# A change to a kernel

A Trainium2 kernel in raw Bass. Each change is traced through the code before it is run; then its result is given, and at the end why.

## The inputs

From the reference program:

~~~python
D_MODEL = 1024
BATCH = 1
SEQ = 512
DEPTH = 2
HEAD_DIM = 64
N_ATTN_HEADS = 8
ATTN_WIDTH = N_ATTN_HEADS * HEAD_DIM
DILATED_PATTERNS = ((128, 1), (512, 4), (2048, 16))
ROPE_THETA = 10000.0
NEG_INF = -1e30
N_DELTA_HEADS = 4
DELTA_DK = 128
DELTA_DV = 128
DELTA_K_WIDTH = N_DELTA_HEADS * DELTA_DK
DELTA_V_WIDTH = N_DELTA_HEADS * DELTA_DV
DELTA_CONV = 4
DELTA_CHUNK = 64
MIX_WIDTH = ATTN_WIDTH + DELTA_V_WIDTH
IN_COLS = 3 * ATTN_WIDTH + 2 * DELTA_K_WIDTH + 2 * DELTA_V_WIDTH + 2 * N_DELTA_HEADS
D_FF = 2816
FFN_CONV = 3
EPS = 1e-6
CHUNK = 64
POOL_WIDTH = D_MODEL // 2
POOL_WINDOWS = (2, 4, 8, 16)
N_POOL_GROUPS = len(POOL_WINDOWS)
POOL_GROUP = POOL_WIDTH // N_POOL_GROUPS
ATTN_WIDTH_2 = D_MODEL - POOL_WIDTH
N_HEADS = ATTN_WIDTH_2 // HEAD_DIM
ROPE_DIM = HEAD_DIM // 4
ROPE_THETA_2 = 500000.0
IDX_HEADS = 8
IDX_DIM = 64
IDX_ROPE_DIM = IDX_DIM // 4
TOPK_MAX = 256
Q_BLOCK = 64
D_FF_2 = 4 * D_MODEL
IN_WIDTH = sum(SPLITS)
def setup_inputs(seed=0):
    out = dict(first_inputs(seed))
    for name, value in second_inputs(seed + 1).items():
        if name != "x":
            out[name + "_2"] = value
    return out
def setup_inputs(seed=0):
    import zlib
    import numpy as np
    out = dict(_drawn_inputs(seed))
    spreads = {}
    factors = {'ffn_conv_b': 3.306,
     'g_pre_mix_2': 3.429,
     'pool_scale_2': 4.934,
     'g_post_mix_2': 4.716,
     'g_pre_ffn_2': 4.478,
     'g_post_ffn_2': 5.022}
    for name, (base, spread) in spreads.items():
        noise = np.random.default_rng([zlib.crc32(name.encode()), seed]).standard_normal(out[name].shape)
        drawn = base * np.exp(spread * noise) if base else spread * noise
        out[name] = __import__('jax').numpy.asarray(drawn.astype(out[name].dtype))
    for name, factor in factors.items():
        out[name] = (out[name] * factor).astype(out[name].dtype)
    return out
~~~

## The kernel

This version passes the check below. Parts that the changes do not touch are left out, as marked.

~~~python
from contextlib import ExitStack
import math
import numpy as np
import concourse.bass as bass
from concourse import mybir
F32 = mybir.dt.float32
F32R = mybir.dt.float32r
I32 = mybir.dt.int32
ALU = mybir.AluOpType
ACT = mybir.ActivationFunctionType
AX_X = mybir.AxisListType.X
P = 128
S = 512
# ... lines 14 to 22 left out
HN = 4
# ... lines 24 to 154 left out
class Signal:
    def __init__(self, ctx, nc, name, per, credit=0):
        self.sem = ctx.enter_context(nc.semaphore(name))
# ... lines 158 to 163 left out
def build(nc, d):
    ctx = ExitStack()
    with ctx:
        def sb(name, shape, dt, c=ctx):
            return c.enter_context(nc.sbuf_tensor(name, shape, dt))
        def signal(name, first, second, credit=0):
            return Signal(ctx, nc, name, (first, second), credit)
# ... lines 171 to 191 left out
            hidH1 = sb("hidH1", [P, NJ, S], F32R, share)
            hidL1 = sb("hidL1", [P, NJ, S], F32R, share)
        with ExitStack() as share:
            qT1 = sb("qT1", [P, 4, S], F32, share)
            kT1 = sb("kT1", [P, 4, S], F32, share)
            v1 = sb("v1", [P, NT, S], F32, share)
            dq = sb("dq", [P, HN, S], F32, share)
            dk = sb("dk", [P, HN, S], F32, share)
            dv = sb("dv", [P, HN, S], F32, share)
            kdec = sb("kdec", [P, NT, HN, P], F32, share)
            qkT = sb("qkT", [P, NT, HN, P], F32, share)
            zT = sb("zT", [P, HN, S], F32, share)
            eb = [sb(f"eb{i}", [P, HN, P], F32, share) for i in range(2)]
            ab = [sb(f"ab{i}", [P, HN, P], F32, share) for i in range(2)]
            xb = [sb(f"xb{i}", [P, HN, P], F32, share) for i in range(2)]
            xtb = [sb(f"xtb{i}", [P, HN, P], F32, share) for i in range(2)]
            mb = [sb(f"mb{i}", [P, HN, P], F32, share) for i in range(2)]
            vn = sb("vn", [P, HN, P], F32, share)
            state = sb("state", [P, HN, P], F32, share)
            gv = sb("gv", [P, 324], F32, share)
            sc1 = sb("sc1", [P, 2, S], F32, share)
            pt1 = sb("pt1", [P, 2, S], F32, share)
            st1 = sb("st1", [P, 17], F32, share)
        with ExitStack() as share:
            mT2 = sb("mT2", [P, KD, S], F32, share)
            hidH2 = sb("hidH2", [P, HCH, S], F32R, share)
            hidL2 = sb("hidL2", [P, HCH, S], F32R, share)
            relu = sb("relu", [P, 2, S], F32, share)
            sq_sum2 = sb("sq_sum2", [P, S], F32, share)
        with ExitStack() as share:
            qT2 = sb("qT2", [P, 4, S], F32, share)
            kT2 = sb("kT2", [P, 4, S], F32, share)
            v2 = sb("v2", [P, NT, S], F32, share)
            iqT = sb("iqT", [P, 4, S], F32, share)
            ikT = sb("ikT", [P, S], F32, share)
            bias2 = sb("bias2", [P, 10 * P], F32, share)
            ir = sb("ir", [P, 2, S], F32, share)
            pu = sb("pu", [P, 2, S], F32, share)
            turn2 = sb("turn2_in", [P, 2, S], F32, share)
            pdH = sb("pdH", [P, 4, S], F32R, share)
            pdL = sb("pdL", [P, 4, S], F32R, share)
            iw = sb("iw", [P, NT, 8], F32, share)
            top8 = sb("top8", [P, 3, 8], F32, share)
            sc2 = sb("sc2", [P, 2, S], F32, share)
            pt2 = sb("pt2", [P, 2, S], F32, share)
            ao2 = sb("ao2", [P, 2, P], F32, share)
            st2 = sb("st2", [P, 17], F32, share)
            rope_r2 = sb("rope_r2", [P, 2, S], F32, share)
        bank = [ctx.enter_context(nc.psum_tensor(f"bank{i}", [P, S], F32)) for i in range(8)]
        ACC = bank[0:2]
        STAT = bank[2]
        DB = bank[0:3]
# ... lines 244 to 249 stand in the diff
        def prm(w, name, a, b):
            o = (PA2 if w.b else PA1)[name][0]
            return par[:, o + a:o + b]
        def prmd(w, name, i):
            return par[:, bass.ds(i + (PA2 if w.b else PA1)[name][0], 1)]
        loaded = [signal(f"loaded{s}", 16 * U1 // 2, 16 * U2 // 2) for s in range(2)]
        w_hi = signal("w_hi", U1, U2, 2)
        w_lo = signal("w_lo", U1, U2, 2)
        unit_done = signal("unit_done", U1, U2, 2)
        acc_free = [signal(f"acc_free{b}", GROUPS[0] // 2, (GROUPS[1] + 1 - b) // 2, 1) for b in range(2)]
        piece_ready = signal("piece_ready", *PIECES)
        piece_hi = signal("piece_hi", *PIECES)
        piece_lo = signal("piece_lo", *PIECES, 2)
        sq_ready = signal("sq_ready", 44, 32)
        sq_used = signal("sq_used", 44, 32, 2)
        sq_summed = signal("sq_summed", 2, 2)
        norm_root = signal("norm_root", 2, 2)
        norm_inv = signal("norm_inv", 2, 2)
        norm_spread = signal("norm_spread", 2, 2)
        rstd_ready = signal("rstd_ready", 2, 2)
        out_root = signal("out_root", 2, 2)
        out_inv = signal("out_inv", 2, 2)
        out_spread = signal("out_spread", 2, 2)
        x_ready = signal("x_ready", 2 * KD, 2 * KD, KD)
        h_high = signal("h_high", 2 * KD, 2 * KD)
        h_low = signal("h_low", 2 * KD, 2 * KD)
        acc_scaled = signal("acc_scaled", 12 + 2 * NJ, 0)
        par_loaded = signal("par_loaded", 16, 16)
        par_in = signal("par_in", 1, 1)
        gw_hi = signal("gw_hi", 1, 1)
        gw_lo = signal("gw_lo", 1, 1)
        gates_raw = signal("gates_raw", 1, 1)
        gates_copied = signal("gates_copied", 1, 1)
        gates_done = signal("gates_done", 1, 1)
        turned = signal("turned", 12, 17)
        turn_done = signal("turn_done", 12, 17, 2)
        sc_done = signal("sc_done", 32, 32)
        sc_read = signal("sc_read", 32, 32, 2)
        nmax = signal("nmax", 32, 32)
        prob = signal("prob", 32, 32)
        pt_done = signal("pt_done", 32, 32)
        pt_copied = signal("pt_copied", 32, 32)
        pv_done = signal("pv_done", 32, 32)
        oa_read = signal("oa_read", 32, 32)
        tro_done = signal("tro_done", 16, 16)
        conv_in = signal("conv_in", 12, 0)
        dn_act = signal("dn_act", 12, 0)
        l2_copied = signal("l2_copied", 8, 0)
        l2_rstd = signal("l2_rstd", 2, 0)
        l2_done = signal("l2_done", 2, 0)
        dn_root = signal("dn_root", 1, 0)
        dn_inv = signal("dn_inv", 1, 0)
        dn_rstd = signal("dn_rstd", 4, 0)
        z_ready = signal("z_ready", 4, 0)
        gate_a = signal("gate_a", 1, 0)
        gate_b = signal("gate_b", 1, 0)
        g_ready = signal("g_ready", 1, 0)
        kd_in = signal("kd_in", 1, 0)
        kd_out = signal("kd_out", 1, 0)
        state_zero = signal("state_zero", 1, 0)
        d_done = signal("d_done", EVENTS, 0)
        d_free = [signal(f"d_free{b}", len(range(b, EVENTS, 3)), 0) for b in range(3)]
        gr_exp = signal("gr_exp", 4, 0)
        e_in = signal("e_in", 4, 0)
        e_ready = signal("e_ready", 4, 0)
        qdec_ready = signal("qdec_ready", 4, 0)
        xt_ready = signal("xt_ready", 4, 0)
        lt_ready = signal("lt_ready", 20, 0)
        glu_in = signal("glu_in", 2 * NJ, 0)
        gelu_done = signal("gelu_done", NJ, 0)
        ix_done = signal("ix_done", 0, 32)
        ix_relu = signal("ix_relu", 0, 32)
        ix_used = signal("ix_used", 0, 32, 2)
        pool_done = signal("pool_done", 0, 4)
        cos_done = signal("cos_done", 0, 13)
        rope_scaled = signal("rope_scaled", 0, 1)
        const_in = ctx.enter_context(nc.semaphore("const_in"))
        const_rest = ctx.enter_context(nc.semaphore("const_rest"))
        x_in = [ctx.enter_context(nc.semaphore(f"x_in{q}")) for q in range(4)]
        pos_in = ctx.enter_context(nc.semaphore("pos_in"))
# ... lines 330 to 335 stand in the diff
            return sq[:, 0, :].rearrange("p (h c) -> p h c", c=P) if c % 2 else state[:, :, :]
        def per_head(ap, n=P):
            return ap.unsqueeze(2).broadcast_to([P, HN, n])
        def over_heads(ap, h=HN):
            return ap.unsqueeze(1).broadcast_to([P, h, ap.shape[-1]])
        def gcol(a, b=None):
            return gv[:, a:a + 16 if b is None else b]
        BA, XA, AX, E1, EBV, SP_, BETA, G_, SM, KDI, KD_, EG, GLB, BG, EA = (
            0, 32, 48, 64, 80, 96, 112, 128, 144, 208, 224, 240, 256, 288, 304)
        def tile4(a, t):
            return gv[:, a + 4 * t:a + 4 * t + 4]
        ao1 = rstd[:, 0:2 * P].rearrange("p (m c) -> p m c", c=P)
        ATT = ((qT1, kT1, v1, sc1, pt1, ao1, st1, 0, N_ATT1), (qT2, kT2, v2, sc2, pt2, ao2, st2, 4, N_ATT2))
        MX, NMX, SUM, RS = 0, 4, 8, 12
        def bias_of(b, i):
            if b == 0:
                return cst("count", S - P * (i + 1), S)
            o = P * (i * (i + 1) // 2)
            return bias2[:, o:o + P * (i + 1)]
        def att_step(n):
            return n // 2 % 4, n // 8, n % 2
        def att_place(w, i, dst):
            f0 = ATT[w.b][7]
            return dst[:, f0:f0 + 4, i * P:i * P + P]
        def xconv(c):
            return xb[c % 2][:, :, :].rearrange("p h c -> p (h c)")
        def turn_src(b, j):
            if b == 0:
                return mb[j % 2][:, :, :].rearrange("p h c -> p (h c)")
            return turn2[:, j % 2, :]
        def turn_dst(b, j):
            if b == 0:
                return (qT1, kT1)[j // 4][:, j % 4, :]
            if j == 0:
                return ikT[:, :]
            return (iqT, qT2, kT2)[(j - 1) // 4][:, (j - 1) % 4, :]
        def l2_stat(i):
            return (kdec, qkT)[i][:, :, :, :]
        DSTAT = bank[3:7]
        def rope_r(b):
            if b == 0:
                return [ab[m][:, :, :].rearrange("p h c -> p (h c)") for m in range(2)]
            return [rope_r2[:, m, :] for m in range(2)]
        def pre_weight(w, half, k):
            return prm(w, "preff", k, k + 1) if half else par_next[:, k:k + 1]
        def angles(i):
            return kdec[:, i, :, :].rearrange("p h c -> p (h c)")
        posi = qkT[:, 0, :, :].rearrange("p h c -> p (h c)").bitcast(I32)
        def gates_place(b):
            return pu[0:8, 0, :] if b else eb[0][0:8, :, :].rearrange("p h c -> p (h c)")
        def turn_of(b, u):
            if b == 0:
# ... lines 388 to 394 left out
        block = ctx.enter_context(nc.Block())
        @block.sync
        def _(sp):
# ... lines 398 to 425 left out
        def _(pool):
# ... lines 427 to 445 left out
            def level(w, t, l):
                pool.tensor_tensor(eb[t % 2][:, :, :], ab[t % 2][:, :, :],
# ... lines 448 to 522 left out
        def _(act):
# ... lines 524 to 545 left out
            def norm(w, half):
# ... lines 547 to 555 left out
                act.activation(root[:, 0, 0:NT], STAT[:, 0:NT], ACT.Sqrt, bias=cst("eps"),
# ... lines 557 to 562 left out
                act.activation(rstd[:, :], STAT[:, :], ACT.Copy).then_inc(rstd_ready.sem, 1)
# ... lines 564 to 571 left out
            def attention(w, n):
                q, k, v, sc, pt, ao, st, _, _ = ATT[w.b]
# ... lines 574 to 613 left out
            for L in range(LAYERS):
# ... lines 615 to 651 left out
                for kind, a, k in ORDER:
# ... lines 653 to 664 left out
                    elif kind == "pre":
                        for t in (2 * a, 2 * a + 1):
# ... lines 667 to 670 left out
                            if k == 0:
                                act.activation(xtb[t % 2][:, :, :], heads(DB[e % 3][:, :]), ACT.Exp).then_inc(gr_exp.sem, 1)
                                act.wait_ge(e_in.sem, e_in.at(w, t + 1))
                                act.activation(eb[t % 2][:, :, :], eb[t % 2][:, :, :], ACT.Exp).then_inc(e_ready.sem, 1)
# ... lines 675 to 693 left out
                act.activation(root[:, 0, :], TRO[:, 0:4 * NT], ACT.Sqrt, bias=cst("eps"),
# ... lines 695 to 784 left out
        def _(dve):
# ... lines 786 to 827 left out
            def copy_gates(w):
                dve.wait_ge(gates_raw.sem, gates_raw.at(w, 1))
                dve.tensor_tensor(gates_place(w.b), TRO[0:8, :], rstd[0:8, :], ALU.mult).then_inc(gates_copied.sem, 1)
# ... lines 831 to 861 left out
            def attention(w, n):
                q, k, v, sc, pt, ao, st, _, n0 = ATT[w.b]
# ... lines 864 to 886 left out
                if n % 8 == 2 and n >= 10:
# ... lines 888 to 890 left out
                    dve.tensor_copy(piece[:, f % 2, :], TRO[:, :]).then_inc(piece_ready.sem, 1)
# ... lines 892 to 937 left out
            def delta_pre(w, t, k):
                e = ev_pre(t, k)
                psum, free = heads(DB[e % 3][:, :]), d_free[e % 3].sem
                E, A, X, XT = (r[t % 2][:, :, :] for r in (eb, ab, xb, xtb))
# ... lines 942 to 967 left out
                    dve.tensor_tensor(XT, XT, psum, ALU.subtract).then_inc(free, 1)
                elif k == 19:
                    dve.tensor_tensor(kdec[:, t, :, :], psum, per_head(tile4(KD_, t)), ALU.mult)
                    dve.tensor_tensor(A, psum, per_head(tile4(BG, t)), ALU.mult)
                    dve.drain().then_inc(free, 1)
                elif k == 20:
                    dve.tensor_tensor(E, psum, per_head(tile4(BETA, t)), ALU.mult).then_inc(free, 1)
            def delta_scan(w, c, j):
                t, p0 = c // 2, c % 2 * CH
                e = ev_scan(c, j)
                if j == 0:
                    dve.wait_ge(d_done.sem, d_done.at(w, e + 1))
                    dve.tensor_tensor(vn[p0:p0 + CH, :, :], dv[p0:p0 + CH, :, t * P:t * P + P],
                                      DB[e % 3][p0:p0 + CH, :].rearrange("p (h c) -> p h c", c=P),
                                      ALU.subtract).then_inc(d_free[e % 3].sem, 1)
                elif j == 1:
                    dve.drain()
                    dve.wait_ge(d_done.sem, d_done.at(w, e + 1))
                    for h in range(HN):
                        a = GLB + 16 * (c % 2) + 4 * t + h
                        dve.scalar_tensor_tensor(state_of(c + 1)[:, h, :], state_of(c)[:, h, :], gv[:, a:a + 1],
                                                 DB[e % 3][:, h * P:h * P + P], ALU.mult, ALU.add)
                    dve.drain().then_inc(d_free[e % 3].sem, 1)
            def delta_out(w, h):
                dve.wait_ge(dn_rstd.sem, dn_rstd.at(w, h + 1))
                dve.wait_ge(z_ready.sem, z_ready.at(w, h + 1))
                new_piece(w, N_DN1 + h)
                dve.scalar_tensor_tensor(piece[:, h % 2, :], dq[:, h, :], prm(w, "dnorm", 0, 1),
                                         DSTAT[h][:, :], ALU.mult, ALU.mult)
                dve.drain()
                dve.tensor_tensor(piece[:, h % 2, :], piece[:, h % 2, :], zT[:, h, :],
                                  ALU.mult).then_inc(piece_ready.sem, 1)
            def rope_arguments():
                R, N, T, A = (angles(i) for i in (2, 1, 0, 3))
                dve.wait_ge(pos_in, 16)
                dve.tensor_copy(T, posi)
                dve.drain()
                dve.tensor_scalar(T, T, cst("invf"), None, ALU.mult)
                dve.drain()
                dve.tensor_scalar(N, T, 1.0 / (2 * math.pi), None, ALU.mult)
                dve.drain()
                dve.tensor_scalar(N, N, 12582912.0, None, ALU.add)
                dve.drain()
                dve.tensor_scalar(N, N, -12582912.0, None, ALU.add)
                dve.drain()
                for part in TWO_PI:
                    dve.scalar_tensor_tensor(T, N, -part, T, ALU.mult, ALU.add)
                    dve.drain()
                dve.tensor_scalar(R, T, PI_BELOW, -PI_BELOW, ALU.min, ALU.max)
                dve.drain()
                dve.tensor_scalar(A, R, -1.0, None, ALU.mult)
# ... lines 1019 to 1024 stand in the diff
            for L in range(LAYERS):
                w = Where(0, L)
                dve.memset(state[:, :, :], 0.0).then_inc(state_zero.sem, 1)
                dve.wait_ge(const_rest, 16)
                norm_scales(w)
                for u in range(28):
                    if 15 <= u < 23:
                        c = u - 15
                        dve.wait_ge(sq_used.sem, sq_used.at(w, 8 + c + 1))
                        dve.tensor_copy(l2_stat(c // 4)[:, c % 4, :, :], heads(STAT[:, :])).then_inc(l2_copied.sem, 1)
                    if 12 <= u < 24:
                        unit_scaled(w, u, ACC[u % 2][:, :], acc_scaled.sem)
                    elif u >= 24:
                        unit_scaled(w, u, zT[:, u - 24, :], acc_free[u % 2].sem)
                    if 1 <= u <= 12:
                        turn_finish(w, u - 1)
                    if u == 1 and L == 0:
                        rope_arguments()
                    if u == 3:
                        copy_gates(w)
                    if 12 <= u < 24:
                        convolve(w, u - 12)
                    if u == 5:
                        delta_gates(w)
                    if u == 7:
                        delta_gates_end(w)
                for i in range(2):
                    tile = (dq, dk)[i][:, :, :]
                    dve.wait_ge(l2_rstd.sem, l2_rstd.at(w, i + 1))
                    dve.tensor_tensor(tile, tile, l2_stat(i).rearrange("p t h c -> p t (h c)"),
                                      ALU.mult).then_inc(l2_done.sem, 1)
                dve.drain()
                for kind, a, k in ORDER:
                    if kind == "att":
                        attention(w, a)
                    elif kind == "small":
                        delta_small(w)
                    elif kind == "pre":
                        delta_pre(w, 2 * a, k)
                        delta_pre(w, 2 * a + 1, k)
                    else:
                        delta_scan(w, a, k)
                dve.wait_ge(dn_root.sem, dn_root.at(w, 1))
                dve.reciprocal(root[:, 1, :], root[:, 0, :]).then_inc(dn_inv.sem, 1)
                for h in range(HN):
                    delta_out(w, h)
                sum_output(w, 0)
                residual(w, 0, "post", (w, 1))
                dve.wait_ge(rstd_ready.sem, rstd_ready.at(w, 2))
                with dve.Fori(0, NJ // 2) as i:
                    for q in range(2):
# ... lines 1076 to 1142 left out
                other = sc2[:, (g + 1) % 2, 0:win]
                dve.tensor_tensor(other, src[:, 0:win], cst("icnt", 0, win), ALU.mult)
                new_piece(w, N_PD2 + g)
                dve.scalar_tensor_tensor(piece[:, g % 2, :], src, 1.0 / win, u, ALU.mult, ALU.subtract)
                dve.drain()
                dve.tensor_tensor(piece[:, g % 2, 0:win], other, u[:, 0:win], ALU.subtract)
                dve.drain().then_inc(piece_ready.sem, 1)
            for L in range(LAYERS):
                w = Where(1, L)
                dve.wait_ge(rope_ready, 1)
                norm_scales(w)
                for u in range(21):
                    if u == 0:
                        copy_gates(w)
                    if u == 2:
                        gate_scale(w)
                    for y in IX_AT.get(u + 1, ()):
                        index_score(w, y)
                    j = turn_of(1, u)
                    if j is not None:
                        turn_finish(w, j)
                    else:
                        pool_window(w, u - POOL_U)
                    for rounds in TOP_AT.get(u, ()):
                        top_round(rounds)
                for g in range(4):
                    a = 21 + g
                    dve.wait_ge(pool_done.sem, pool_done.at(w, g + 1))
                    new_piece(w, N_PY2 + g)
                    dve.tensor_scalar(piece[:, g % 2, :], ACC[a % 2][:, :], prm(w, "pscale", g, g + 1), None,
                                      ALU.mult).then_inc(acc_free[a % 2].sem, 1)
                    dve.drain().then_inc(piece_ready.sem, 1)
                for n in range(SLOTS):
                    attention(w, n)
                    if n in TOP_STEPS:
                        top_round(TOP_STEPS[n])
                sum_output(w, 0)
                residual(w, 0, "post", (w, 1))
                dve.wait_ge(rstd_ready.sem, rstd_ready.at(w, 2))
                for c in range(FCHUNKS):
                    with dve.Fori(0, HCH // 2) as i:
                        for s in range(2):
                            bk = (33 + s) % 2
                            dve.wait_ge(unit_done.sem, unit_done.at(w, i * 2 + 30 + 32 * c + s + 1))
                            dve.wait_ge(piece_hi.sem, piece_hi.at(w, i * 2 + N_HID2 + HCH * c + s - 1))
                            dve.scalar_tensor_tensor(relu[:, s, :], ACC[bk][:, :], 0.0, rstd[:, :], ALU.max,
                                                     ALU.mult).then_inc(acc_free[bk].sem, 1)
                def add_chunk(k):
                    bk = (49 + k) % 2
                    dve.wait_ge(unit_done.sem, unit_done.at(w, 46 + 32 * (FCHUNKS - 1) + 2 * k + 2))
                    dve.tensor_tensor(mT2[:, k, :], mT2[:, k, :], ACC[bk][:, :], ALU.add).then_inc(acc_free[bk].sem, 1)
                sum_output(w, 1, add_chunk)
# ... lines 1195 to 1200 stand in the diff
                     between=(), whole=(0, 0)):
                pe.wait_ge(w_lo.sem, w_lo.at(w, 2 * i2 + s + 1))
                if first:
                    pe.wait_ge(acc_free[bk].sem, acc_free[bk].at(w, a2))
                for k in range(tiles):
                    if pieces is not None:
                        n = whole[1] if whole[0] <= k < whole[1] else k + 1
                        pe.wait_ge(piece_lo.sem, piece_lo.at(w, pieces + n))
                    c = (w0 + k) * P
                    for j, (wt, rhs) in enumerate(((wH, rhs_hi(k)), (wL, rhs_hi(k)), (wH, rhs_lo(k)))):
                        mm = pe.matmul(ACC[bk][:, :], wt[:, s, c:c + P], rhs, start=first and k == 0 and j == 0,
                                       stop=last and k == tiles - 1 and j == 2)
                    for n, small in enumerate(between):
                        if k == n + tiles - 1 - len(between):
                            small()
                if done is None:
                    return mm
                mm.then_inc(unit_done.sem, 1)
            def h_hi(k):
                return hH[:, k, :]
            def h_lo(k):
                return hL[:, k, :]
            def token_sums(out, squares, **group):
                for t in range(NT):
                    mm = pe.matmul(out(t), squares[:, t * P:t * P + P], cst("ones", 0, 1), **group)
                return mm
            def add_token_sums(bank_, squares, first, last):
                for t in range(NT):
                    mm = pe.matmul(bank_[:, t:t + 1], squares[:, t * P:t * P + P], cst("ones", 0, 1),
                                   start=first and t == 0, stop=last and t == NT - 1)
                return mm
            def spread_tokens(bank_, inv):
                for t in range(NT):
                    mm = pe.matmul(bank_[:, t * P:t * P + P], inv[:, t:t + 1].broadcast_to([P, P]), ident,
                                   start=True, stop=True)
                return mm
            def first_pair(w, i2, banks, a2, half):
                r0 = SQ_NORM[w.b][half]
                for s in range(2):
                    pe.wait_ge(w_lo.sem, w_lo.at(w, 2 * i2 + s + 1))
                    pe.wait_ge(acc_free[banks[s]].sem, acc_free[banks[s]].at(w, a2[s]))
                for k in range(KD):
                    c = k * P
                    pe.wait_ge(h_high.sem, h_high.at(w, KD * half + k + 1))
                    for s in range(2):
                        for j, wt in enumerate((wH, wL)):
                            pe.matmul(ACC[banks[s]][:, :], wt[:, s, c:c + P], hH[:, k, :], start=k == 0 and j == 0,
                                      stop=False)
                    pe.wait_ge(sq_ready.sem, sq_ready.at(w, r0 + k + 1))
                    add_token_sums(STAT, sq[:, k % 2, :], k == 0, k == KD - 1).then_inc(sq_used.sem, 1)
                for s in range(2):
                    for k in range(KD):
# ... lines 1253 to 1259 left out
            def norm_scale(w, half):
                pe.wait_ge(norm_inv.sem, norm_inv.at(w, half + 1))
                spread_tokens(STAT, rtok).then_inc(norm_spread.sem, 1)
            def output_sum(w, half):
# ... lines 1264 to 1270 left out
                keep_warm(WARM, 10)
            def l2_sum(w, c):
# ... lines 1273 to 1277 left out
                pe.matmul(STAT[:, :], cst("ones"), sq[:, c % 2, :], start=True, stop=True).then_inc(sq_used.sem, 1)
# ... lines 1279 to 1298 left out
            def narrow(w):
                pe.wait_ge(gw_lo.sem, gw_lo.at(w, 1))
                for k in range(KD):
                    for j, (a, g) in enumerate(((hH, gwH), (hH, gwL), (hL, gwH))):
                        mm = pe.matmul(TRO[0:8, :], g[:, k * 8:k * 8 + 8], a[:, k, :],
# ... lines 1304 to 1309 left out
            def keep_warm(free, n):
                for _ in range(n):
                    pe.matmul(free[:, 0:P], cst("ones"), ident, start=True, stop=True)
            def attention(w, n):
                q, k, v, sc, pt, ao, st, _, n0 = ATT[w.b]
# ... lines 1315 to 1334 left out
                    pe.wait_ge(pt_copied.sem, pt_copied.at(w, m + 1))
                    if m:
                        pe.wait_ge(oa_read.sem, oa_read.at(w, m))
                    for j in range(i + 1):
                        mm = pe.matmul(OA[:, 0:HD], pt[:, m % 2, j * P:j * P + P],
                                       v[:, j, (2 * f + h) * HD:(2 * f + h) * HD + HD], start=j == 0, stop=j == i)
                    mm.then_inc(pv_done.sem, 1)
                if n >= 4 and n % 2 == 0:
                    p = (n - 4) // 2
                    pe.wait_ge(oa_read.sem, oa_read.at(w, 2 * p + 2))
                    if p % 4 == 0 and p >= 4:
                        pe.wait_ge(piece_ready.sem, piece_ready.at(w, n0 + p // 4))
                    pe.transpose(TRO[:, p % 4 * P:p % 4 * P + P], ao[:, p % 2, :], ident).then_inc(tro_done.sem, 1)
            def start(w, e, *operands):
                latest = {}
                for x_ in (e - 3, *operands):
                    latest[x_ % 3] = max(latest.get(x_ % 3, x_), x_)
                for b_, x_ in latest.items():
                    if x_ >= 0:
                        pe.wait_ge(d_free[b_].sem, d_free[b_].at(w, x_ // 3 + 1))
                return DB[e % 3]
            def delta_small(w):
                pe.wait_ge(g_ready.sem, g_ready.at(w, 1))
                for b in range(2):
                    pe.wait_ge(acc_free[b].sem, acc_free[b].at(w, 14))
                pe.wait_ge(l2_copied.sem, l2_copied.at(w, 8))
                out = start(w, 0)
                pe.matmul(out[:, 0:16], cst("upto"), gcol(G_, G_ + 16), start=True, stop=True)
                for i, name in enumerate(("even", "odd")):
                    pe.matmul(out[i * CH:i * CH + CH, 16:32], cst(name).broadcast_to([P, CH]), gcol(G_, G_ + 16),
                              start=True, stop=True)
                    mm = pe.matmul(out[:, 32 + 16 * i:48 + 16 * i], cst(name).broadcast_to([P, P]),
                                   gcol(G_, G_ + 16), start=True, stop=True)
                mm.then_inc(d_done.sem, 1)
            def delta_pre(w, t, k):
                operands = {5: (4,), 6: (5,), 7: (5,), 18: (17, 16), 21: (20, 18), 22: (19,)}.get(k, ())
                if k in (8, 11, 14, 17):
                    operands = (k - 2,)
                elif k in (9, 12, 15, 10, 13, 16):
                    operands = ((k - 1, k - 2) if k % 3 == 0 else (k - 2, k - 3))
                e = ev_pre(t, k)
                out = start(w, e, *(ev_pre(t, o) for o in operands))
                tc = slice(t * P, t * P + P)
                LT, A, X, XT, M = (r[t % 2] for r in (eb, ab, xb, xtb, mb))
                two = {}
                if k == 0:
                    two = {h: (gv[:, G_ + 4 * t + h:G_ + 4 * t + h + 1].broadcast_to([P, P]), cst("upto")) for h in range(HN)}
                elif k == 1:
                    two = {h: (gv[:, BETA + 4 * t + h:BETA + 4 * t + h + 1].broadcast_to([P, P]), ident) for h in range(HN)}
                elif k == 2:
                    pe.wait_ge(l2_done.sem, l2_done.at(w, 2))
                    two = {h: (dk[:, h, tc], dk[:, h, tc]) for h in range(HN)}
                elif k == 3:
                    two = {h: (dk[:, h, tc], dq[:, h, tc]) for h in range(HN)}
                elif k == 4:
                    pe.wait_ge(xt_ready.sem, xt_ready.at(w, t + 1))
                elif k in (5, 8, 11, 14, 17):
                    l = (k - 5) // 3 + 1
                    pe.wait_ge(lt_ready.sem, lt_ready.at(w, 10 * (t // 2) + 2 * (l - 1) + t % 2 + 1))
                    two = {h: (LT[:, h, :], X[:, h, :]) for h in range(HN)}
                elif k in (6, 9, 12, 15):
                    two = {h: (XT[:, h, :], M[:, h, :]) for h in range(HN)}
                elif k in (7, 10, 13, 16, 18):
                    two = {h: (M[:, h, :], XT[:, h, :]) for h in range(HN)}
                elif k == 20:
                    pe.wait_ge(dn_act.sem, dn_act.at(w, 12))
                elif k == 21:
                    two = {h: (XT[:, h, :], LT[:, h, :]) for h in range(HN)}
                elif k == 22:
                    two = {h: (A[:, h, :], XT[:, h, :]) for h in range(HN)}
                for h in range(HN):
                    o = out[:, h * P:h * P + P]
                    if h in two:
                        mm = pe.matmul(o, two[h][0], two[h][1], start=True, stop=True)
                    elif k == 4:
                        mm = pe.transpose(o, XT[:, h, :], ident)
                    else:
                        mm = pe.transpose(o, (dk if k == 19 else dv)[:, h, tc], ident)
                mm.then_inc(d_done.sem, 1)
            def delta_scan(w, c, j):
                t, p0 = c // 2, c % 2 * CH
                cc = slice(c * CH, c * CH + CH)
                e = ev_scan(c, j)
                old = state_of(c)
                if j == 0:
                    last_state = (ev_scan(c - 1, 1),) if c else ()
                    out = start(w, e, ev_pre(t, 21), ev_pre(t, 22), *last_state)
                    if c == 0:
                        pe.wait_ge(state_zero.sem, state_zero.at(w, 1))
                    for h in range(HN):
                        mm = pe.matmul(out[p0:p0 + CH, h * P:h * P + P], dk[:, h, cc], old[:, h, :],
                                       start=True, stop=True)
                elif j == 1:
                    out = start(w, e, ev_scan(c, 0))
                    for h in range(HN):
                        mm = pe.matmul(out[:, h * P:h * P + P], kdec[p0:p0 + CH, t, h, :], vn[p0:p0 + CH, h, :],
                                       start=True, stop=True)
                else:
                    out = start(w, e)
                    pe.wait_ge(qdec_ready.sem, qdec_ready.at(w, t + 1))
                    for h in range(HN):
                        o = out[:, h * CH:h * CH + CH]
                        pe.matmul(o, old[:, h, :], dq[:, h, cc], start=True, stop=False)
                        mm = pe.matmul(o, vn[p0:p0 + CH, h, :], qkT[p0:p0 + CH, t, h, p0:p0 + CH],
                                       start=False, stop=True)
                mm.then_inc(d_done.sem, 1)
            with pe.Fori(0, LAYERS) as L:
                w = Where(0, L)
                first_pair(w, 0, (0, 1), (0, 0), 0)
                pe.wait_ge(const_rest, 16)
                for u in range(1, 28):
                    if u > 1:
                        unit(w, u // 2, u % 2, u % 2, u // 2, KD, h_hi, h_lo)
                    if u == 5:
                        pe.wait_ge(gates_copied.sem, gates_copied.at(w, 1))
                    if 1 <= u <= 12:
                        turn(w, u - 1)
                    if u == 5:
                        narrow_turn(w)
                    if u == 3:
                        narrow(w)
                    if 14 <= u < 22:
                        l2_sum(w, u - 14)
                for kind, a, k in ORDER:
# ... lines 1459 to 1468 stand in the diff
                keep_warm(ACC[0], 14)
                pe.wait_ge(piece_ready.sem, piece_ready.at(w, N_ATT1 + 4))
                for h in range(HN):
                    pe.wait_ge(sq_ready.sem, sq_ready.at(w, 16 + h + 1))
                    token_sums(lambda t, h=h: TRO[:, 4 * t + h:4 * t + h + 1], sq[:, h % 2, :], start=True,
                               stop=True).then_inc(sq_used.sem, 1)
                pe.wait_ge(dn_inv.sem, dn_inv.at(w, 1))
                for h in range(HN):
                    for t in range(NT):
                        mm = pe.matmul(DSTAT[h][:, t * P:t * P + P],
                                       root[:, 1, 4 * t + h:4 * t + h + 1].broadcast_to([P, P]), ident,
                                       start=True, stop=True)
                    mm.then_inc(dn_rstd.sem, 1)
                with pe.Fori(0, KD // 2) as i:
                    for s in range(2):
                        unit(w, i + 14, s, s, i + 14, KD, h_hi, h_lo, pieces=(N_ATT1, None)[s], whole=(0, 4))
                output_sum(w, 0)
                first_pair(w, 18, (0, 1), (18, 18), 1)
                with pe.Fori(1, NJ) as i:
                    for s in range(2):
                        unit(w, i + 18, s, s, i + 18, KD, h_hi, h_lo)
                with pe.Fori(0, KD // 2) as i:
                    for m in range(2):
                        for u in range(3):
                            y = 3 * m + u
                            unit(w, i * 3 + 40 + y // 2, y % 2, m, i + 40, min(8, NJ - 8 * u),
                                 lambda k, u=u: hidH1[:, 8 * u + k, :], lambda k, u=u: hidL1[:, 8 * u + k, :],
                                 first=u == 0, last=u == 2, pieces=N_HID1 + 8 * u if m == 0 else None)
                output_sum(w, 1)
            with pe.Fori(0, LAYERS) as L:
                w = Where(1, L)
                first_pair(w, 0, (0, 1), (0, 0), 0)
                for u in range(21):
                    if u > 1:
                        unit(w, u // 2, u % 2, u % 2, u // 2, KD, h_hi, h_lo,
                             between=[lambda y=y: index_logits(w, y) for y in IX_AT.get(u, ())])
                    if u == 2:
                        pe.wait_ge(gates_copied.sem, gates_copied.at(w, 1))
                    if u and turn_of(1, u - 1) is not None:
                        turn(w, turn_of(1, u - 1))
                    if u == 0:
                        narrow(w)
                    if u == 2:
                        narrow_turn(w)
                turn(w, turn_of(1, 20))
                for g in range(4):
                    a = 21 + g
# ... lines 1516 to 1521 stand in the diff
                    attention(w, n)
                    keep_warm(STAT, 3)
                with pe.Fori(0, KD // 2) as i:
                    for s in range(2):
                        unit(w, i + 11, s, (25 + s) % 2, i + 12 + s, KD, h_hi, h_lo, pieces=(N_PY2, None)[s],
                             whole=(4, 8))
                output_sum(w, 0)
                first_pair(w, 15, (1, 0), (16, 17), 1)
                for c in range(FCHUNKS):
                    with pe.Fori(1 - c, HCH // 2) as i:
                        for s in range(2):
                            unit(w, i + 15 + 16 * c, s, (33 + s) % 2, i + 12 * c + 16 + s, KD, h_hi, h_lo)
                    with pe.Fori(0, KD // 2) as i:
                        for m in range(2):
                            for s in range(2):
                                unit(w, i * 2 + 23 + 16 * c + m, s, (49 + m) % 2, i + 12 * c + 24 + m, KD,
                                     lambda k, s=s: hidH2[:, 8 * s + k, :], lambda k, s=s: hidL2[:, 8 * s + k, :],
                                     first=s == 0, last=s == 1,
                                     pieces=N_HID2 + HCH * c + 8 * s if m == 0 else None)
                output_sum(w, 1)
def tiles(a):
    return a.reshape(a.shape[0] // P, P, a.shape[1]).transpose(1, 0, 2)
def unit_of(a):
    u = tiles(a).reshape(P, -1)
    return np.pad(u, ((0, 0), (0, KD * P - u.shape[1])))
def columns(a, order):
    return [unit_of(a[:, c * P:c * P + P]) for c in order]
def channel_cols(a):
    return a.reshape(-1, P).T
def kernel(**inputs):
    import concourse.bacc as bacc
    from concourse.bass_utils import run_bass_kernel_spmd
    z = {k: np.ascontiguousarray(v) for k, v in inputs.items()}
    interleave = [c for j in range(NJ) for c in (j, NJ + j)]
    w0, w1, par0, par1 = [], [], [], []
    for l in range(LAYERS):
        win = z["w_in"][l]
        w0 += columns(win, range(28)) + columns(z["w_out"][l], range(KD)) + columns(z["ffn_w_in"][l], interleave)
        down = z["ffn_w_out"][l]
        for m in range(KD):
            w0 += [unit_of(down[r * P:min(r + 8, NJ) * P, m * P:m * P + P]) for r in (0, 8, 16)]
        fconv = z["ffn_conv_w"][l].reshape(FCONV, 2 * NJ, P)[:, interleave]
        par0.append(np.concatenate([
            channel_cols(z["norm_pre_mix"][l]), channel_cols(z["norm_post_mix"][l]),
            channel_cols(z["norm_pre_ffn"][l]), channel_cols(z["norm_post_ffn"][l]),
            z["dn_conv_w"][l].reshape(DCONV, 12, P).transpose(2, 1, 0).reshape(P, -1),
            z["dn_norm_w"][l][:, None],
            np.broadcast_to(z["dn_a_log"][l], (P, 4)), np.broadcast_to(z["dn_dt_bias"][l], (P, 4)),
            fconv.transpose(2, 1, 0).reshape(P, -1),
            z["ffn_conv_b"][l].reshape(2 * NJ, P)[interleave].T,
            tiles(win[:, 28 * P:]).reshape(P, -1)], axis=1))
        win = z["w_in_2"][l]
# ... lines 1574 to 1602 left out
~~~

## The check

Each version is built for the chip and then run in the instruction-level simulator with its race detector on. The run must end, and the outputs must be finite and agree with the reference within bounds. A version can fail by a data race, a semaphore race, a deadlock, NaN or inf, wrong values, a read of memory that it has not written, or a refusal by the build. The simulator fills memory that was never written with NaN and refuses most reads of bytes that still belong to an earlier tile. The race detector takes semaphore waits and drains, with what follows from them, as order. Queue order serves between TensorE's matmuls and transposes, except in the row-tile case below; on another engine it does not order a compute instruction's write after an earlier compute instruction's read, whatever the distance. It also counts as data races, when nothing orders them, two engines on one PSUM bank and 32-partition quadrant, reads included; two matmuls from different row tiles of one tiling mode into one bank and quadrant; and two Pool instructions in which different Q7 cores both read or both write the same 16 partitions, the cores being counted from each operand's start partition. A wait on an engine's compute instruction covers its earlier compute instructions. Most reads of SBUF or PSUM bytes last written under another tensor's name are refused, padding included.

## Change 1, to the kernel above

~~~diff
--- before.py
+++ after.py
@@ -244,6 +244,7 @@
         SC = bank[3:5]
         PT, OA, TRO = bank[5:8]
         OSUM, R1, WARM = bank[5], bank[6], bank[4]
+        IDLE = bank[6][:, P:2 * P]
         def cst(name, a=0, b=None):
             o, n = CAT[name]
             return const[:, o + a:o + (n if b is None else b)]
@@ -330,6 +331,7 @@
         rope_sin_in = ctx.enter_context(nc.semaphore("rope_sin_in"))
         rope_ready = ctx.enter_context(nc.semaphore("rope_ready"))
         stored = ctx.enter_context(nc.semaphore("stored"))
+        warm_in = ctx.enter_context(nc.semaphore("warm_in"))
         def heads(ap):
             return ap.rearrange("p (h c) -> p h c", c=P)
         def state_of(c):
@@ -1019,6 +1021,7 @@
                 dve.drain()
                 dve.tensor_tensor(A, A, R, ALU.max)
                 dve.drain().then_inc(rope_sin_in, 1)
+            dve.memset(eb[0][:, 0, :], 1.0).then_inc(warm_in, 1)
             dve.wait_ge(const_in, 16)
             dve.wait_ge(par_loaded.sem, par_loaded.at(Where(0, 0), 16))
             lows(Where(0, 0), 0)
@@ -1195,6 +1198,9 @@
                 residual(w, 1, "postff", layer_after(w))
         @block.tensor
         def _(pe):
+            pe.wait_ge(warm_in, 1)
+            for _ in range(30):
+                pe.matmul(WARM[:, 0:P], eb[0][:, 0, :], eb[0][:, 0, :], start=True, stop=True)
             pe.wait_ge(const_in, 16)
             ident = cst("ident")
             def unit(w, i2, s, bk, a2, tiles, rhs_hi, rhs_lo, first=True, last=True, pieces=None, w0=0, done=True,
@@ -1459,10 +1465,14 @@
                     if kind == "att":
                         attention(w, a)
                     elif kind == "small":
+                        keep_warm(IDLE, 16)
                         delta_small(w)
+                        keep_warm(IDLE, 3)
                     elif kind == "pre":
                         delta_pre(w, 2 * a, k)
                         delta_pre(w, 2 * a + 1, k)
+                        if k < 2:
+                            keep_warm(IDLE, 9)
                     else:
                         delta_scan(w, a, k)
                 start(w, EVENTS, EVENTS - 2, EVENTS - 1)
@@ -1516,6 +1526,8 @@
                     mm = unit(w, 10, 1, a % 2, a // 2, 1, lambda k, g=g: pdH[:, g, :], lambda k, g=g: pdL[:, g, :],
                               pieces=N_PD2 + g, w0=g, done=None)
                     mm.then_inc(pool_done.sem, 1)
+                    if g == 1:
+                        keep_warm(STAT, 24)
                 pe.wait_ge(pool_done.sem, pool_done.at(w, 4))
                 pe.nop().then_inc(unit_done.sem, 1)
                 for n in range(SLOTS):
~~~

### Trace

1. Hunks in order.
 - `IDLE = bank[6][:, P:2 * P]`: columns 128–255 of PSUM bank 6.
 - New semaphore `warm_in`.
 - DVE memset of `eb[0][:, 0, :]` to 1.0, increment 1.
 - PE start: wait `warm_in` ≥ 1, then 30 matmuls into `WARM[:, 0:P]`, bank 4.
 - `ORDER` loop: 16 matmuls into IDLE before `delta_small`, 3 after, and 9 after each "pre" pair with `k < 2`.
 - Pool loop of the second block: 24 matmuls into `STAT` (bank 2) after `g == 1`.

2. Are the start matmuls fed with written bytes? The memset writes `eb[0][:, 0, :]`, 128 × 128 F32, and PE reads exactly that slice under the same name. `pe.wait_ge(warm_in, 1)` follows the increment attached to the memset, so the value has landed. Neither side waits on the other in a circle: the memset stands before DVE's `const_in` wait. Both operands are fp32 in SBUF and the output is 128 columns of one bank, so they are legal.

3. Who overwrites `eb[0]` next? For b = 0, `copy_gates` writes `eb[0][0:8]` after `gates_raw`, a signal that comes from the PE after `narrow`. PE matmuls complete in order, so the 30 reads are over by then. Bank 4 has no other printed user this early; its later use comes after PE writes on the same queue. The semaphore has one increment and one wait, outside the layer loops, so no count is reused.

4. `keep_warm(STAT, 24)` at g = 1: does anyone still read bank 2? `act.activation(rstd[:, :], STAT[:, :], ACT.Copy)` reads it and signals `rstd_ready`. The pool unit waits `piece_lo` for `N_PD2 + g`, and pooled pieces come from projections scaled with `rstd`, long after that copy. The bank used by `index_logits` is left out, so that corner cannot be closed from print. No printed index line names `STAT`.

5. Bank 6 next. `PT, OA, TRO = bank[5:8]` makes `OA` bank 6, and `R1` is bank 6 too. Column disjointness does not help: the Trainium skill's PSUM page says that a TensorE write and an engine read in the same bank and quadrant collide at different addresses as well. The check counts this as a data race. IDLE spans all 128 partitions, hence all four quadrants of bank 6.

6. Are the clears harmful? Each IDLE matmul has `start=True` and clears the written-bits of bank 6. The attention group `for j in range(i + 1)` is issued unbroken, and IDLE calls sit outside `attention`, so no open accumulation loses its bits. Values stay right.

7. Are IDLE writes ordered after reads of `OA`? PE attention issues PV for m, `mm.then_inc(pv_done.sem, 1)`, and another engine reads `OA[:, 0:HD]` and raises `oa_read`. The protection is `if m: pe.wait_ge(oa_read.sem, oa_read.at(w, m))`, placed before the next PV. `keep_warm` holds no wait at all.

8. First trips: for a = 0, k = 0 and 1, attention may not have reached a PV yet, so bank 6 may be idle. At "small", preceding units have waited on `acc_free`, which covers earlier DVE reads from the turns. No fault is established there.

9. Middle trip: a = 1, k = 0. `eb`, `ab`, `xb` are indexed by `t % 2`, so t = 2 and 3 reuse the buffers of t = 0 and 1; this pair must come after the first pair's work. With 32 attention steps sharing the same `ORDER`, PV steps have probably run by then. The PE waits in `start` are on `d_free` for e − 3: for the second event of the pair that is the first event of the preceding pair, if a pre pair precedes. An attention step between the two positions leaves its `OA` read uncovered by that free.

10. Does the transpose's wait cover it? At even n ≥ 4, `p = (n - 4) // 2` waits `oa_read` 2p + 2 = n − 2. At n = 10 this is 8 reads, steps 0–7. If PV at n = 10 is for m = 8, its read is the ninth and stays open when IDLE is written. The definition of m and `ORDER` are left out, so exact adjacency cannot be shown; no printed line closes the gap.

11. Weighing: start-up and STAT additions look ordered. The IDLE writes after the later "pre" pairs lack any `oa_read` wait and share a bank with a live PSUM result. The forecast is a bank conflict on bank 6, an `OA` read against a warm matmul; a pass would need `ORDER` to place a freeing event after every such read.

Verdict before the run: it fails with a data race (chance of passing: 42 in 100).

### Result

The version failed with a data race.

~~~text
PsumBankConflict: PSUM bank conflict (core 0): DVE READ(bank6) and the earlier PE WRITE(bank6) both use PSUM bank 6, partitions 0-31, and nothing orders them: the earlier instruction is PE instruction #1082 and engine DVE is only synchronized with PE instructions through #1071.
Prior Instruction I-10735 :  PE Matmult out=[dt.float32@bank6_set+128:[[512, 128], [1, 128]]] in=[dt.float32@const_set:[[3104, 128], [1, 128]], dt.float32@const_set+128:[[3104, 128], [1, 128]]] start_tensor_calc=True stop_tensor_calc=True tile_size=(128, 128) tile_position=(0, 0) 
Current Instruction I-5319 : DVE TensorScalarPtr wait:S[tro_done]>=4 out=[dt.float32@rstd_set+128:[[512, 128], [1, 64]]] in=[dt.float32@bank6_set:[[512, 128], [1, 64]], dt.float32@st1_set+14:[[17, 128], [1, 1]]] op0=AluOpType.mult reverse0=False op1=AluOpType.bypass reverse1=False apply_transpose=False is_tensor_scalar_addr=False is_scalar_tensor_tensor=False is_tensor_tensor_scan=False negate_second_output=False  update:S[oa_read]++1
  Fil
~~~

## Trying a fix

Steps 7, 9 and 10 found it. The message's DVE read of `bank6` is the `OA` read that raises `oa_read`. PE #1082, writing `bank6_set+128`, is a `keep_warm(IDLE, 9)` matmul, while DVE is synchronized only through PE #1071. One repair is a bank that PE owns: the next event's `DB` bank.

~~~diff
--- before.py
+++ after.py
@@ -1468,10 +1468,10 @@
                         keep_warm(IDLE, 16)
                         delta_small(w)
-                        keep_warm(IDLE, 3)
+                        keep_warm(start(w, 1), 3)
                     elif kind == "pre":
                         delta_pre(w, 2 * a, k)
                         delta_pre(w, 2 * a + 1, k)
                         if k < 2:
-                            keep_warm(IDLE, 9)
+                            keep_warm(start(w, ev_pre(2 * a + 1, k) + 1), 9)
                     else:
                         delta_scan(w, a, k)
~~~

`start` waits for the free of the bank's last event, and nobody reads that bank again until PE issues the next event, so the warm matmuls are ordered both ways. The next event repeats the same wait, and its count does not change. A deadlock would need that free to depend on a later item of `ORDER`, which is unlikely. The 16 matmuls before `delta_small` stay in bank 6, likely before any `OA` result. The `STAT` burst in the second block remains the main untested risk. Chance of passing: 85 in 100.

The patched version passed the check.

The run confirms that the bank-6 conflict is gone, and the patch cures it; the patched version was not run on a chip. That #1082 came from a `keep_warm(IDLE, 9)` call is a guess at the left-out `ORDER`: both edits ran together. The nine moved matmuls after a "pre" pair now wait for a `d_free` first, giving up filling that wait. The three after `delta_small` do not: `start(w, 1)` looks at event 1 − 3, which is negative, so it waits for nothing, and the `acc_free` waits inside `delta_small` stand ahead of them for bank 1. That `ev_pre(2 * a + 1, k) + 1` names the next event on the PE queue rests on the left-out event numbering and `ORDER`. The 16 before `delta_small` still write bank 6 without a wait of their own, another place to mend if `ORDER` changes.

## Why change 1 failed

The rule is the check's, and the PSUM page agrees: a TensorE write and a VectorE read in one bank and quadrant collide even at disjoint columns. Before the change, the next product into `OA` stood behind the `oa_read` wait inside `attention`; the filler stood outside it. On a chip the collision raises `PSUM_COLLISION` and mostly corrupts the read, if the two overlap in time (not run).

The trace in hindsight. The forecast was right. Steps 5 and 7 decided it, and both hold. Step 10's count also holds: n − 2 reads, hence 8 at n = 10, which leaves the next product's read open. The failing read looks like m = 10, since it uses `st1` column 14 (`RS` 12 plus 2) and waits `tro_done` 4; step 10's example was m = 8. Steps 9 and 10 rested on the left-out `ORDER`, event numbering and the definition of m; step 10 said so of `ORDER` and m. Step 8 found no fault at "small", and the patched version keeps the 16 matmuls there in bank 6 and passes. Step 4 left bank 2 open because the bank of `index_logits` is unseen; the patched version keeps `keep_warm(STAT, 24)` and the start-up matmuls, which settles both for the simulator.

To carry over. When filler matmuls are added, check the PSUM bank and quadrants they write, not only the columns. Every read or write there by another engine must be ordered: before the filler, by a wait ahead of it on the PE queue, or after it, by a wait that covers the filler.
